# A change to a kernel

A Trainium2 kernel in Tile. Each change is traced through the code before it is run; then its result is given, and at the end why.

## The inputs

From the reference program:

~~~python
D_MODEL = 2048
BATCH = 1
SEQ = 512
DEPTH = 1
HEAD_DIM = 64
D_MIX = D_MODEL
SWA_HEADS = D_MIX // (2 * HEAD_DIM)
SWA_KV_HEADS = SWA_HEADS // 4
SB_HEADS = D_MIX // (2 * HEAD_DIM)
GQA_GROUP = SWA_HEADS // SWA_KV_HEADS
WINDOW = 128
BLOCK = 128
N_BUCKETS = 32
MAX_DISTANCE = 128
D_FF = 4 * D_MODEL
EPS = 1e-6
SWA_Q_W = SWA_HEADS * HEAD_DIM
SWA_KV_W = SWA_KV_HEADS * HEAD_DIM
SB_W = SB_HEADS * HEAD_DIM
D_IN = SWA_Q_W + 2 * SWA_KV_W + 3 * SB_W
D_CAT = SWA_Q_W + SB_W
kernel_name = "hymba_swa_sink_stickbreaking_sqrelu"
_drawn_inputs = setup_inputs
def setup_inputs(seed: int = 0) -> dict:
    key = jax.random.key(seed)
    ks = jax.random.split(key, 13)
    f32 = jnp.float32
    x = jax.random.normal(ks[0], (BATCH, SEQ, D_MODEL), f32)
    norm_attn_g = 1.0 + 0.02 * jax.random.normal(ks[1], (DEPTH, D_MODEL), f32)
    w_in = jax.random.normal(ks[2], (DEPTH, D_MODEL, D_IN), f32) * D_MODEL ** -0.5
    q_norm_g = 1.0 + 0.02 * jax.random.normal(ks[3], (DEPTH, HEAD_DIM), f32)
    k_norm_g = 1.0 + 0.02 * jax.random.normal(ks[4], (DEPTH, HEAD_DIM), f32)
    sinks = 0.5 * jax.random.normal(ks[5], (DEPTH, SWA_HEADS), f32)
    rel_bias = 0.5 * jax.random.normal(ks[6], (N_BUCKETS, SWA_HEADS), f32)
    swa_out_g = 1.0 + 0.02 * jax.random.normal(ks[7], (DEPTH, SWA_Q_W), f32)
    sb_out_g = 1.0 + 0.02 * jax.random.normal(ks[8], (DEPTH, SB_W), f32)
    w_out = jax.random.normal(ks[9], (DEPTH, D_CAT, D_MODEL), f32) * D_CAT ** -0.5
    norm_mlp_g = 1.0 + 0.02 * jax.random.normal(ks[10], (DEPTH, D_MODEL), f32)
    w_up = jax.random.normal(ks[11], (DEPTH, D_MODEL, D_FF), f32) * D_MODEL ** -0.5
    w_down = jax.random.normal(ks[12], (DEPTH, D_FF, D_MODEL), f32) * D_FF ** -0.5
    return {"x": x, "norm_attn_g": norm_attn_g, "w_in": w_in, "q_norm_g": q_norm_g,
            "k_norm_g": k_norm_g, "sinks": sinks, "rel_bias": rel_bias,
            "swa_out_g": swa_out_g, "sb_out_g": sb_out_g, "w_out": w_out,
            "norm_mlp_g": norm_mlp_g, "w_up": w_up, "w_down": w_down}
def setup_inputs(seed=0):
    import zlib
    import numpy as np
    out = dict(_drawn_inputs(seed))
    spreads = {}
    factors = {'q_norm_g': 4.68,
     'k_norm_g': 5.938,
     'sinks': 31.144,
     'swa_out_g': 76.833,
     'sb_out_g': 80.678,
     'norm_mlp_g': 14.3}
    for name, (base, spread) in spreads.items():
        noise = np.random.default_rng([zlib.crc32(name.encode()), seed]).standard_normal(out[name].shape)
        drawn = base * np.exp(spread * noise) if base else spread * noise
        out[name] = __import__('jax').numpy.asarray(drawn.astype(out[name].dtype))
    for name, factor in factors.items():
        out[name] = (out[name] * factor).astype(out[name].dtype)
    return out
~~~

## The kernel

This version passes the check below. Parts that the changes do not touch are left out, as marked.

~~~python
import math
from collections import deque
from contextlib import ExitStack
from functools import partial
import numpy as np
import concourse.bass as bass
import concourse.tile as tile
from concourse import mybir
from concourse._compat import with_exitstack
F32 = mybir.dt.float32
F32R = mybir.dt.float32r
AF = mybir.ActivationFunctionType
ALU = mybir.AluOpType
AX = mybir.AxisListType
PSUM = bass.MemoryType.PSUM
DRAM = bass.MemoryType.DRAM
P = 128
T = 512
NT = T // P
D = 2048
KD = D // P
DFF = 8192
DH = 64
NH = 16
NB = 32
QW, KVW, SBW = 1024, 256, 1024
O1, O2, O3, O4, O5 = QW, QW + KVW, QW + 2 * KVW, QW + 2 * KVW + SBW, QW + 2 * KVW + 2 * SBW
EPS = 1e-6
NEG = -1.0e30
RV = 384
LAG = 11
CHAIN = 3
LN_SCALE = 2.0 ** -44
def bias_select():
    max_exact = NB // 2
    d = np.arange(P)
    ratio = np.maximum(d, 1).astype(np.float32) / max_exact
    large = max_exact + (np.log(ratio) / math.log(128 / max_exact) * (NB - max_exact)).astype(np.int32)
    bucket = np.where(d < max_exact, d, np.minimum(large, NB - 1))
    e = np.zeros((NB + 1, RV), np.float32)
    for i in range(RV):
        dist = 255 - i
        if 0 <= dist < P:
            e[bucket[dist], i] = 1.0
        else:
            e[NB, i] = NEG
    return e
@with_exitstack
def hymba_layer(ctx: ExitStack, tc: tile.TileContext, x, norm_attn_g, w_in, q_norm_g, k_norm_g,
# ... lines 50 to 54 left out
    const = ctx.enter_context(tc.tile_pool(name="const", bufs=1))
    dram = ctx.enter_context(tc.tile_pool(name="dram", bufs=1, space=DRAM))
    wst = ctx.enter_context(tc.tile_pool(name="wst", bufs=4))
    whl = ctx.enter_context(tc.tile_pool(name="whl", bufs=4))
    sm = ctx.enter_context(tc.tile_pool(name="sm", bufs=4))
    pp = ctx.enter_context(tc.tile_pool(name="pp", bufs=4, space=PSUM))
    pa = ctx.enter_context(tc.tile_pool(name="pa", bufs=4, space=PSUM))
    odd, even, attn = ExitStack(), ExitStack(), ExitStack()
    big = {1: odd.enter_context(tc.tile_pool(name="big1", bufs=KD // 2)),
           0: even.enter_context(tc.tile_pool(name="big0", bufs=KD // 2))}
    edge = ctx.enter_context(tc.tile_pool(name="edge", bufs=1, side="right"))
    edge.tile([P, 120], F32, name="pad_right")
    once = attn.enter_context(tc.tile_pool(name="once", bufs=1, side="right"))
    qkp = attn.enter_context(tc.tile_pool(name="qkp", bufs=7, side="right"))
    vp = attn.enter_context(tc.tile_pool(name="vp", bufs=8, side="right"))
    wtp = attn.enter_context(tc.tile_pool(name="wtp", bufs=2, side="right"))
    wk = attn.enter_context(tc.tile_pool(name="wk", bufs=2, side="right"))
    def bank(name):
        return pa.tile([P, 512], F32, tag="pa", name=name)
    def split(st, hi, lo):
        cast = nc.scalar.copy(out=hi, in_=st)
        nc.vector.tensor_tensor(out=lo, in0=st, in1=hi.bitcast(F32), op=ALU.subtract)
        return cast
    def wchunk(load, name, perm=None):
        st = wst.tile([P, 2, 512], F32, tag="st", name=f"st_{name}")
        load(st)
        hi = whl.tile([P, 2, 512], F32R, tag="hi", name=f"hi_{name}")
        lo = whl.tile([P, 2, 512], F32R, tag="lo", name=f"lo_{name}")
        if perm is None:
            split(st, hi, lo)
        else:
# ... lines 86 to 90 left out
        return hi, lo
    last_in = [None]
    def cols(w, c0):
        v = w.rearrange("(k p) c -> p k c", p=P)
        def load(st, c):
            last_in[0] = nc.sync.dma_start(out=st, in_=v[:, 2 * c:2 * c + 2, c0:c0 + 512])
        return lambda c: partial(load, c=c)
    def mm3(ps, a, b, first, last):
        (ah, al), (bh, bl) = a, b
        nc.tensor.matmul(ps, ah, bh, start=first, stop=False)
        nc.tensor.matmul(ps, ah, bl, start=False, stop=False)
        nc.tensor.matmul(ps, al, bh, start=False, stop=last)
    ident = const.tile([P, P], F32, name="ident")
    nc.scalar.dma_start(out=ident, in_=eye)
    NG = 50
    gT = const.tile([P, NG], F32, name="gT")
    gin = wk.tile([16, P], F32, tag="wb", name="gin")
    nc.scalar.dma_start(out=gin, in_=norm_attn_g.rearrange("o (k p) -> (o k) p", p=P))
    xv = x.rearrange("(t p) c -> p t c", p=P)
    ss1 = const.tile([P, NT, 4], F32, name="ss1")
    hT = []
    kv_src = cols(w_in, O1)
    def xblock(n):
        xb = wtp.tile([P, NT, 512], F32, tag="wt", name=f"xb{n}")
        if n == 0:
            nc.sync.dma_start(out=xb[:, :, 0:256], in_=xv[:, :, 0:256])
            kv_parts.append(wchunk(kv_src(0), "kv0"))
            nc.sync.dma_start(out=xb[:, :, 256:512], in_=xv[:, :, 256:512])
        else:
            nc.sync.dma_start(out=xb, in_=xv[:, :, n * 512:(n + 1) * 512])
        return xb
    def xpose(n, xb):
        for kk in range(4):
            k = 4 * n + kk
            tr = bank(f"xt{k}")
            for t in range(NT):
                nc.tensor.transpose(tr[:, t * P:(t + 1) * P], xb[:, t, kk * P:(kk + 1) * P], ident)
            h = big[k % 2].tile([P, 2, T], F32R, tag="big", name=f"hT{k}")
            nc.scalar.mul(out=h[:, 0], in_=tr, mul=gT[:, k:k + 1])
            nc.vector.scalar_tensor_tensor(out=h[:, 1], in0=tr, scalar=gT[:, k:k + 1],
                                           in1=h[:, 0].bitcast(F32), op0=ALU.mult, op1=ALU.subtract)
            hT.append(h)
    def xsquares(n, xb):
        for t in range(NT):
            junk = wk.tile([P, 512], F32, tag="wd", name=f"jx{n}_{t}")
            nc.scalar.activation(out=junk, in_=xb[:, t], func=AF.Square, accum_out=ss1[:, t, n:n + 1])
    kv_parts = []
    gps = bank("gps")
    nc.tensor.transpose(gps[:, 0:16], gin, ident[0:16, 0:16])
    nc.vector.tensor_copy(out=gT[:, 0:16], in_=gps[:, 0:16])
    xbs = [xblock(0)]
    ps_kv = [pp.tile([P, 512], F32, tag="pp", name=f"ps_kv{m}") for m in range(4)]
    def kv_products(n, parts):
        for cc, (hi, lo) in enumerate(parts):
            for m in range(4):
                ms = slice(m * P, (m + 1) * P)
                for kk in range(2):
                    k = 4 * n + 2 * cc + kk
                    mm3(ps_kv[m], (hi[:, kk, ms], lo[:, kk, ms]), (hT[k][:, 0], hT[k][:, 1]), k == 0, k == KD - 1)
    for n in range(4):
        if n:
            kv_parts = [wchunk(kv_src(2 * n), f"kv{2 * n}")]
        if n + 1 < 4:
            xbs.append(xblock(n + 1))
        kv_parts.append(wchunk(kv_src(2 * n + 1), f"kv{2 * n + 1}"))
        xpose(n, xbs[n])
        if n + 1 < 4:
            kv_products(n, kv_parts)
        xsquares(n, xbs[n])
    graw = wk.tile([NG, P], F32, tag="wa", name="graw")
# ... lines 161 to 168 left out
    nc.tensor.transpose(gps2[:, 0:NG], graw, ident[0:NG, 0:NG])
    nc.vector.tensor_copy(out=gT[:, 16:NG], in_=gps2[:, 16:NG])
    nc.vector.tensor_scalar(out=gT[:, 48:49], in0=gT[:, 48:49], scalar1=0.125, scalar2=None, op0=ALU.mult)
    lnb = const.tile([P, 1], F32, name="lnb")
    nc.vector.memset(lnb, 0.5 * math.log(LN_SCALE))
    epsb = const.tile([P, 1], F32, name="epsb")
    nc.vector.memset(epsb, EPS * LN_SCALE)
    c15 = const.tile([P, 1], F32, name="c15")
    nc.vector.memset(c15, 1.5)
    ones2 = const.tile([P, 2], F32, name="ones2")
    nc.vector.memset(ones2, 1.0)
    bo32 = wk.tile([P, P], F32, tag="wb", name="bo32")
    nc.vector.memset(bo32, 0.0)
    for s in range(2):
        nc.vector.memset(bo32[s * DH:(s + 1) * DH, s * DH:(s + 1) * DH], 1.0 / DH)
    bo = const.tile([P, P], F32R, name="bo")
    nc.vector.tensor_copy(out=bo, in_=bo32)
    def rsqrt(ms, y, t1):
        nc.scalar.activation(out=y, in_=ms, func=AF.Ln, scale=LN_SCALE)
        nc.scalar.activation(out=y, in_=y, func=AF.Exp, scale=-0.5, bias=lnb)
        nc.scalar.square(out=t1, in_=y)
        nc.vector.tensor_tensor(out=t1, in0=ms, in1=t1, op=ALU.mult)
        nc.vector.tensor_scalar(out=t1, in0=t1, scalar1=-0.5, scalar2=1.5, op0=ALU.mult, op1=ALU.add)
        nc.vector.tensor_tensor(out=y, in0=y, in1=t1, op=ALU.mult)
    def rnorm(sums, n, r, name):
        ms = sm.tile([P, NT], F32, tag="ms", name=f"ms_{name}")
        t1 = sm.tile([P, NT], F32, tag="t1", name=f"t1_{name}")
        nc.vector.tensor_scalar(out=ms, in0=sums, scalar1=1.0 / n, scalar2=EPS, op0=ALU.mult, op1=ALU.add)
        rsqrt(ms, r, t1)
    def spread(r, dst, name):
        ps = bank(f"sp_{name}")
        for t in range(NT):
            nc.tensor.transpose(ps[:, t * P:(t + 1) * P], r[:, t:t + 1].broadcast_to([P, P]), ident)
        nc.vector.tensor_copy(out=dst, in_=ps)
    r1 = const.tile([P, NT], F32, name="r1")
    r1s = sm.tile([P, NT], F32, tag="rs", name="r1s")
    nc.vector.tensor_reduce(out=r1s, in_=ss1, axis=AX.X, op=ALU.add)
    rnorm(r1s, D, r1, "r1")
    rbc = once.tile([P, T], F32, name="rbc")
    spread(r1, rbc, "r1")
    kv_products(3, kv_parts)
    sel_sb = wk.tile([NB + 1, RV], F32, tag="wc", name="sel_sb")
    nc.scalar.dma_start(out=sel_sb, in_=sel)
    rb = const.tile([NB + 1, NH], F32, name="rb")
    nc.vector.memset(rb, 1.0)
    nc.scalar.dma_start(out=rb[0:NB], in_=rel_bias)
    sink = const.tile([P, NH], F32, name="sink")
# ... lines 216 to 218 left out
    rv = wk.tile([NH, RV], F32, tag="we", name="rv")
    nc.vector.tensor_copy(out=rv, in_=bps[0:NH, 0:RV])
    skew = dram.tile([NH, P, RV], F32, name="skew")
    nc.scalar.dma_start(out=skew, in_=rv.rearrange("h (o i) -> h o i", o=1).broadcast_to([NH, P, RV]))
    def bias_ap(h):
        a = skew[h]
        return bass.AP(tensor=a.tensor, offset=a.offset + P - 1, ap=[[RV - 1, P], [1, 2 * P]])
    chains, units, flight, clock = [], deque(), deque(), [0]
    def enqueue(pair_units):
        for u in pair_units:
            units.append((clock[0] + LAG, u))
    def pump():
        clock[0] += 1
        chains[:] = [g for g in chains if next(g, None) is not None]
        if clock[0] % 2:
            begun = bool(units) and units[0][0] <= clock[0]
            if begun:
                begin, end = units.popleft()[1]
                begin()
                flight.append(end)
            flight.append(None) if not begun and flight else None
        elif len(flight) > 1:
            end = flight.popleft()
            if flight[0] is None:
                flight.clear()
            end()
    def drain():
        while units or flight:
            pump()
    def group_T(src, name, evac, perm=None, after=None):
        ps, done = [pp.tile([P, 512], F32, tag="pp", name=f"ps_{name}{m}") for m in range(4)], []
        for c in range(KD // 2):
            hi, lo = wchunk(src(c), f"{name}{c}", perm)
            for m in range(4):
                ms = slice(m * P, (m + 1) * P)
                for kk in range(2):
                    k = 2 * c + kk
                    mm3(ps[m], (hi[:, kk, ms], lo[:, kk, ms]), (hT[k][:, 0], hT[k][:, 1]),
                        k == 0, k == KD - 1)
                if c == KD // 2 - 1:
                    done.append(evac(m, ps[m]))
                if m % 2:
                    pump()
# ... lines 262 to 264 left out
    def hilo(src, o):
        nc.scalar.copy(out=o[:, 0], in_=src)
        nc.gpsimd.tensor_tensor(out=o[:, 1], in0=src, in1=o[:, 0].bitcast(F32), op=ALU.subtract)
    def evacuated(ps, by, name):
        f = wk.tile([P, T], F32, tag="nf", bufs=4, name=f"f_{name}")
        nc.vector.scalar_tensor_tensor(out=f, in0=ps, scalar=by, in1=rbc, op0=ALU.mult, op1=ALU.mult)
        return f
    def normed(ps, gcol, name):
        qf = evacuated(ps, 1.0, name)
        o = qkp.tile([P, 2, T], F32R, tag="qk", name=f"hl_{name}")
        def chain():
            sq = wk.tile([P, T], F32, tag="wb", name=f"sq_{name}")
            nc.scalar.square(out=sq, in_=qf)
            sh = wk.tile([P, T], F32R, tag="wc", name=f"sh_{name}")
            nc.scalar.copy(out=sh, in_=sq)
            sl = wk.tile([P, T], F32R, tag="wd", name=f"sl_{name}")
            nc.vector.tensor_tensor(out=sl, in0=sq, in1=sh.bitcast(F32), op=ALU.subtract)
            for _ in range(CHAIN):
                yield True
            mp = bank(f"mp_{name}")
            nc.tensor.matmul(mp, bo, sh, start=True, stop=False)
            nc.tensor.matmul(mp, bo, sl, start=False, stop=True)
            y = wk.tile([P, T], F32, tag="wc", name=f"y_{name}")
            t1 = wk.tile([P, T], F32, tag="wd", name=f"qt_{name}")
            nc.scalar.activation(out=y, in_=mp, func=AF.Ln, scale=LN_SCALE, bias=epsb)
            nc.scalar.activation(out=y, in_=y, func=AF.Exp, scale=-0.5, bias=lnb)
            nc.scalar.square(out=t1, in_=y)
            nc.vector.scalar_tensor_tensor(out=t1, in0=mp, scalar=EPS, in1=t1, op0=ALU.add, op1=ALU.mult)
            nc.scalar.activation(out=t1, in_=t1, func=AF.Identity, scale=-0.5, bias=c15)
            nc.vector.scalar_tensor_tensor(out=qf, in0=qf, scalar=gT[:, gcol:gcol + 1], in1=y,
                                           op0=ALU.mult, op1=ALU.mult)
            nc.vector.tensor_tensor(out=qf, in0=qf, in1=t1, op=ALU.mult)
            hilo(qf, o)
        g = chain()
        next(g)
        chains.append(g)
        return o
    def scaled(ps, by, name):
        f = evacuated(ps, by, name)
        o = qkp.tile([P, 2, T], F32R, tag="qk", name=f"hl_{name}")
        hilo(f, o)
        return o
    oscr = dram.tile([2 * 8, P, T], F32, name="oscr")
    const.tile([P, 24], F32, name="pad_left")
    sm.tile([P, 32], F32, tag="pad", bufs=1, name="pad_small")
    S = [once.tile([P, T], F32, name=f"S{b}") for b in range(2)]
    def finish_o(av, branch, c, keep=False):
        if c == 0:
            nc.scalar.square(out=S[branch], in_=av)
        else:
            sq = wk.tile([P, T], F32, tag="we", name=f"osq{branch}_{c}")
            nc.scalar.square(out=sq, in_=av)
            nc.gpsimd.tensor_tensor(out=S[branch], in0=S[branch], in1=sq, op=ALU.add)
        if keep:
            return parts(av, branch, c)
        o = wk.tile([P, T], F32, tag="we", name=f"o{branch}_{c}")
        nc.scalar.copy(out=o, in_=av)
        nc.sync.dma_start(out=oscr[8 * branch + c], in_=o)
        return None
    def parts(src, branch, c):
        g = gT[:, 32 + 8 * branch + c:33 + 8 * branch + c]
        o = big[branch].tile([P, 2, T], F32R, tag="big", name=f"ohl{branch}_{c}")
        nc.scalar.mul(out=o[:, 0], in_=src, mul=g)
        nc.vector.scalar_tensor_tensor(out=o[:, 1], in0=src, scalar=g, in1=o[:, 0].bitcast(F32),
                                       op0=ALU.mult, op1=ALU.subtract)
        return o
    def fetch(branch, c):
        f = wk.tile([P, T], F32, tag="we", name=f"of{branch}_{c}")
        nc.sync.dma_start(out=f, in_=oscr[8 * branch + c])
        return parts(f, branch, c)
    def kv_evac(m, ps):
        if m < 2:
            return normed(ps, 49, f"k{m}")
        return evacuated(ps, 1.0, f"v{m}")
    kT0, kT1, vf0, vf1 = [kv_evac(m, ps_kv[m]) for m in range(4)]
    kT = [kT0, kT1]
    va = [vp.tile([P, KVW], F32, tag="v", name=f"va{t}") for t in range(NT)]
    def va_turn():
        yield True
        for t in range(NT):
            tr = bank(f"vt{t}")
            for m, f in enumerate((vf0, vf1)):
                nc.tensor.transpose(tr[:, m * P:(m + 1) * P], f[:, t * P:(t + 1) * P], ident)
            nc.vector.tensor_copy(out=va[t], in_=tr[:, 0:KVW])
    chains.append(va_turn())
    def swa_pair(g, m, q, turned):
        c = 4 * g + m
        k = kT[g]
        heads = (8 * g + m, 8 * g + m + 4)
        bias = []
        def load_bias():
            bias.append(wk.tile([P, 2, 2 * P], F32, tag="bias", bufs=4, name=f"bias{c}"))
            with tc.issue_after(last_in[0].ins):
                for s in range(2):
                    nc.sync.dma_start(out=bias[0][:, s], in_=bias_ap(heads[s]))
        prs_of = {}
        def scores(hf):
            sc = [bank(f"sc{c}_{hf}{s}") for s in range(2)]
            for nn in range(2):
                n = 2 * hf + nn
                k0 = max(n - 1, 0) * P
                o0 = nn * 256 if n else P
                for a, b in ((0, 0), (0, 1), (1, 0)):
                    for s in range(2):
                        rows = slice(s * DH, (s + 1) * DH)
                        nc.tensor.matmul(sc[s][:, o0:o0 + 256], q[rows, a, n * P:(n + 1) * P],
                                         k[rows, b, k0:k0 + 256],
                                         start=(a == 0 and b == 0), stop=(a == 1))
            return sc
        def softmax(hf, sc):
            prs = []
            bt = bias[0]
            for s in range(2):
                h = heads[s]
                pr = wk.tile([P, 2, 256], F32, tag=("wa", "wb")[s], name=f"pr{c}_{hf}{s}")
                scv = sc[s].rearrange("p (n k) -> p n k", n=2)
                if hf == 0:
                    nc.gpsimd.memset(pr[:, 0, 0:P], NEG)
                    nc.vector.tensor_tensor(out=pr[:, 0, P:], in0=scv[:, 0, P:], in1=bt[:, s, P:], op=ALU.add)
                    nc.vector.tensor_tensor(out=pr[:, 1], in0=scv[:, 1], in1=bt[:, s], op=ALU.add)
                else:
                    nc.vector.tensor_tensor(out=pr, in0=scv,
                                            in1=bt[:, s:s + 1].broadcast_to([P, 2, 256]), op=ALU.add)
                mx = sm.tile([P, 2], F32, tag="mx", name=f"mx{c}_{hf}{s}")
                nc.vector.tensor_reduce(out=mx, in_=pr, axis=AX.X, op=ALU.max)
                nm = sm.tile([P, 2], F32, tag="nm", name=f"nm{c}_{hf}{s}")
                nc.vector.tensor_scalar(out=nm, in0=mx, scalar1=sink[:, h:h + 1], scalar2=-1.0,
                                        op0=ALU.max, op1=ALU.mult)
                den = sm.tile([P, 2], F32, tag="den", name=f"den{c}_{hf}{s}")
                es = sm.tile([P, 2], F32, tag="es", name=f"es{c}_{hf}{s}")
                for nn in range(2):
                    nc.scalar.activation(out=pr[:, nn], in_=pr[:, nn], func=AF.Exp, bias=nm[:, nn:nn + 1],
                                         accum_out=den[:, nn:nn + 1])
                nc.scalar.activation(out=es, in_=nm, func=AF.Exp, bias=sink[:, h:h + 1])
                nc.vector.tensor_tensor(out=den, in0=den, in1=es, op=ALU.add)
                nc.vector.reciprocal(out=den, in_=den)
                for nn in range(2):
                    nc.gpsimd.tensor_scalar(out=pr[:, nn], in0=pr[:, nn], scalar1=den[:, nn:nn + 1],
                                            scalar2=1.0, op0=ALU.mult, op1=ALU.mult)
                prs.append(pr)
            return prs
        def turn(hf, prs):
            b0 = 1 if hf == 0 else 0
            f0 = 0 if hf == 0 else 3 * P
            for s in range(2):
                tr = bank(f"ptr{c}_{hf}{s}")
                prf = prs[s].rearrange("p n k -> p (n k)")
                for b in range(b0, 4):
                    nc.tensor.transpose(tr[:, b * P:(b + 1) * P], prf[:, b * P:(b + 1) * P], ident)
                nc.vector.tensor_copy(out=turned[m][:, s, f0:f0 + (4 - b0) * P], in_=tr[:, b0 * P:])
        def begin(hf):
            if hf == 0:
                load_bias()
            prs_of[hf] = softmax(hf, scores(hf))
        def end(hf):
            if hf == 0:
                turned[m] = wtp.tile([P, 2, 7 * P], F32, tag="wt", name=f"pt{c}")
            turn(hf, prs_of.pop(hf))
            if hf == 0 or m % 2 == 0:
                return
            for s in range(2):
                kv = slice((2 * g + s) * DH, (2 * g + s + 1) * DH)
                av = bank(f"av{c}_{s}")
                for j in (0, 2, 1, 3):
                    n = min(256, T - j * P)
                    for r in range(2):
                        nc.tensor.matmul(av[r * DH:(r + 1) * DH, j * P:j * P + n], va[j][:, kv],
                                         turned[m - 1 + r][:, s, j * 256:j * 256 + n],
                                         start=(j == 0), stop=(j == 3))
                finish_o(av, 0, 4 * g + 2 * s + m // 2)
        return [(partial(begin, hf), partial(end, hf)) for hf in range(2)]
    qperm = (lambda st: st.rearrange("p (s m d) -> p m s d", s=2, m=4, d=DH),
             lambda st: st.rearrange("p (m s d) -> p m s d", s=2, m=4, d=DH))
    for g in range(2):
        qs = group_T(cols(w_in, 512 * g), f"qa{g}_", lambda m, ps, g=g: normed(ps, 48, f"q{g}{m}"), perm=qperm)
        turned = {}
        for m in range(4):
            enqueue(swa_pair(g, m, qs[m], turned))
    def v_group(o):
        ps = [pp.tile([P, 512], F32, tag="pp", name=f"ps_v{o}{t}") for t in range(NT)]
        src = cols(w_in, O5 + 512 * o)
        vs = []
        for c in range(KD // 2):
            hi, lo = wchunk(src(c), f"v{o}_{c}")
            for t in range(NT):
# ... lines 450 to 453 left out
                if c == KD // 2 - 1:
                    v = vp.tile([P, 512], F32, tag="v", name=f"v{o}_{t}")
                    nc.scalar.mul(out=v, in_=ps[t], mul=r1[:, t:t + 1])
                    vs.append(v)
                if t % 2:
                    pump()
        return vs
    def sb_pair(c, q, k, vs, keep):
        wt, ws_of = [], {}
        def scores(i):
            wn = max((i + 1) * P, 256)
            sc = [bank(f"z{c}_{i}{s}") for s in range(2)]
            for a, b in ((0, 0), (0, 1), (1, 0)):
                for s in range(2):
                    rows = slice(s * DH, (s + 1) * DH)
                    nc.tensor.matmul(sc[s][:, 0:wn], q[rows, a, i * P:(i + 1) * P], k[rows, b, 0:wn],
                                     start=(a == 0 and b == 0), stop=(a == 1))
            return sc
        def weights(i, sc):
            w = (i + 1) * P
            dg = slice(i * P, (i + 1) * P)
            ws = []
            for s in range(2):
                z = sc[s][:, 0:w]
                a = wk.tile([P, 512], F32, tag=("wa", "wc")[s], name=f"a{c}_{i}{s}")[:, 0:w]
                b = wk.tile([P, 512], F32, tag=("wb", "wd")[s], name=f"b{c}_{i}{s}")[:, 0:w]
                nc.scalar.activation(out=a, in_=z, func=AF.Abs)
                nc.scalar.activation(out=a, in_=a, func=AF.Exp, scale=-1.0)
                nc.scalar.activation(out=a, in_=a, func=AF.Ln, bias=1.0)
                nc.vector.scalar_tensor_tensor(out=b, in0=z, scalar=0.0, in1=a, op0=ALU.max, op1=ALU.add)
                nc.gpsimd.affine_select(out=b[:, dg], in_=b[:, dg], pattern=[[-1, P]], compare_op=ALU.is_gt,
                                        fill=0.0, base=0, channel_multiplier=1)
                nc.vector.tensor_tensor_scan(out=a[:, ::-1], data0=ones2[:, 0:1].broadcast_to([P, w]),
                                             data1=b[:, ::-1], initial=0.0, op0=ALU.mult, op1=ALU.add)
                nc.vector.tensor_tensor(out=b, in0=z, in1=a, op=ALU.subtract)
                nc.gpsimd.affine_select(out=b[:, dg], in_=b[:, dg], pattern=[[-1, P]], compare_op=ALU.is_gt,
                                        fill=NEG, base=0, channel_multiplier=1)
                nc.scalar.activation(out=b, in_=b, func=AF.Exp)
                ws.append(b)
            return ws
        def turn(i, ws):
            w = (i + 1) * P
            for s in range(2):
                tr = bank(f"wtr{c}_{i}{s}")
                for j in range(i + 1):
                    nc.tensor.transpose(tr[:, j * P:(j + 1) * P], ws[s][:, j * P:(j + 1) * P], ident)
                nc.vector.tensor_copy(out=wt[s][:, 0:i + 1, i * P:w],
                                      in_=tr[:, 0:w].rearrange("p (j q) -> p j q", q=P))
        def begin(i):
            ws_of[i] = weights(i, scores(i))
        def end(i):
            if i == 0:
                wt.extend(wtp.tile([P, 4, 512], F32, tag="wt", name=f"wt{c}_{s}") for s in range(2))
            turn(i, ws_of.pop(i))
            if i < 3:
                return
            av = bank(f"bv{c}")
            cc = c % 4
            for j in range(4):
                for s in range(2):
                    nc.tensor.matmul(av[s * DH:(s + 1) * DH, j * P:],
                                     vs[j][:, (2 * cc + s) * DH:(2 * cc + s + 1) * DH],
                                     wt[s][:, j, j * P:], start=(j == 0), stop=(j == 3))
            o = finish_o(av, 1, c, keep)
            if o is not None:
                ohl[1, c] = o
        return [(partial(begin, i), partial(end, i)) for i in range(4)]
    ohl = {}
    def fetch_a(c):
        if c:
            ohl[0, c - 1] = fetch(0, c - 1)
    qkv = w_in[:, O3:O5].rearrange("(k p) (s c) -> p k s c", p=P, s=2)
    for o in range(2):
        vs = v_group(o)
        for hq in range(2):
            qd = 2 * o + hq
            def src(c, qd=qd):
                def load(st):
                    for kk in range(2):
                        nc.sync.dma_start(out=st[:, kk].rearrange("p (s c) -> p s c", s=2),
                                          in_=qkv[:, 2 * c + kk, :, qd * 256:(qd + 1) * 256])
                return load
            q0, q1, k0, k1 = group_T(src, f"qk{qd}_",
                                     lambda m, ps, qd=qd: scaled(ps, 0.125 if m < 2 else 1.0, f"b{qd}{m}"),
                                     after=fetch_a if qd == 3 else None)
            for pr, (q, k) in enumerate(((q0, k0), (q1, k1))):
                c = 2 * qd + pr
                enqueue(sb_pair(c, q, k, vs, keep=(qd == 3)))
    def branch_scale(b):
        ps = bank(f"rs{b}")
        for t in range(NT):
            nc.tensor.matmul(ps[:, 2 * t:2 * t + 2], S[b][:, t * P:(t + 1) * P], ones2, start=True, stop=True)
        r = const.tile([P, NT], F32, name=f"rb{b}")
        rnorm(ps[:, 0:2 * NT].rearrange("p (t o) -> p t o", o=2)[:, :, 0], QW, r, f"b{b}")
        return r
    wo = w_out.rearrange("(k p) n -> p k n", p=P)
    ascr = dram.tile([4, P, NT, 512], F32, name="ascr")
    def out_group(b, n, evac, ahead=None, between=None, within=None):
        ps = [pp.tile([P, 512], F32, tag="pp", name=f"ps_o{b}{n}{t}") for t in range(NT)]
        for c2 in range(4):
            def load(st, c2=c2):
                nc.sync.dma_start(out=st, in_=wo[:, 8 * b + 2 * c2:8 * b + 2 * c2 + 2, n * 512:(n + 1) * 512])
            hi, lo = wchunk(load, f"o{b}{n}{c2}")
            if ahead:
                ahead(c2)
            for t in range(NT):
                ts = slice(t * P, (t + 1) * P)
# ... lines 561 to 566 left out
                if t % 2:
                    pump()
                if within and (c2, t) == (1, 1):
                    within()
            if between and c2 in (1, 2):
                between(c2 - 1)
    def fetch_two(b):
        def ahead(c2):
            for c in (2 * c2, 2 * c2 + 1):
                if (b, c) not in ohl:
                    ohl[b, c] = fetch(b, c)
        return ahead
    rs, xs_of = {}, {}
    def evac_a(n, t, ps):
        xs = xs_of.pop(t)
        nc.vector.scalar_tensor_tensor(out=xs, in0=ps, scalar=rs[0][:, t:t + 1], in1=xs, op0=ALU.mult, op1=ALU.add)
        nc.sync.dma_start(out=ascr[n, :, t], in_=xs)
    def ahead_a(n, fetching):
        def ahead(c2):
            if fetching:
                fetching(c2)
            if c2 == 2:
                for t in range(NT):
                    xs_of[t] = wk.tile([P, 512], F32, tag="bias", bufs=4, name=f"xs{n}{t}")
                    nc.sync.dma_start(out=xs_of[t], in_=xv[:, t, n * 512:(n + 1) * 512])
        return ahead
    def scale_a():
        rs[0] = branch_scale(0)
    for n in range(4):
        out_group(0, n, evac_a, within=scale_a if n == 0 else None, ahead=ahead_a(n, fetch_two(0) if n == 0 else fetch_two(1) if n == 3 else None))
    drain()
    even.close()
    HP = T // 2
    KP = KD // 2
    G = DFF // 256
    x2scr = dram.tile([4, P, NT, 512], F32, name="x2scr")
    ss2 = const.tile([P, NT, 4], F32, name="ss2")
    rp = const.tile([P, NT], F32, name="rp")
# ... lines 605 to 608 left out
    def begin_b(c2):
        if c2 == 1:
            rs[1] = branch_scale(1)
            attn.close()
            for k in range(6):
                hp[k] = mlp.enter_context(tc.tile_pool(name=f"h2_{k}", bufs=1, side="right"))
            pools["sp"] = mlp.enter_context(tc.tile_pool(name="sp", bufs=2, side="right"))
            pools["xw"] = tail.enter_context(tc.tile_pool(name="xw", bufs=4, side="right"))
    h2 = {}
    xts = {}
    def evac_b(n, t, ps):
        xt = pools["xw"].tile([P, 512], F32, tag="xt", name=f"x2_{n}{t}")
# ... lines 621 to 623 left out
        xs = pools["xw"].tile([P, 512], F32, tag="xs", bufs=5, name=f"xs2_{n}{t}")
        nc.scalar.activation(out=xs, in_=xt, func=AF.Square, accum_out=ss2[:, t, n:n + 1])
        xts[n, t] = xt, xs
        if n == 0:
            if t < NT - 1:
                return
            ms = sm.tile([P, NT], F32, tag="ms", name="ms_rp")
# ... lines 631 to 638 left out
    def turn_x2(n, kk, banks):
        k = 2 * n + kk
        hq = (pools["aba"] if k == KP - 1 else pools["xw"]).tile([P, 8, HP], F32, tag="a" if k == KP - 1 else "hq",
                                                                 bufs=1, name=f"hq{k}")
        trs, gains = [], [gT[:, 16 + 2 * k + r:17 + 2 * k + r] for r in range(2)]
        for r in range(2):
            tr = banks.tile([P, 512], F32, tag="pa" if banks is pa else "pp", name=f"x2t{k}{r}")
            c0 = (2 * kk + r) * P
            for t in range(NT):
                nc.tensor.transpose(tr[:, t * P:(t + 1) * P], xts[n, t][:, c0:c0 + P], ident)
            trs.append(tr.rearrange("p (b t) -> p b t", b=2))
            nc.scalar.mul(out=hq[:, 1:3] if r else hq[:, 0::7], in_=trs[r], mul=gains[r])
        hi = hp[k].tile([P, 7, HP], F32R, name=f"h2h{k}", tag=f"h{k}")
        lo = hp[k].tile([P, 7, HP], F32R, name=f"h2l{k}", tag=f"l{k}")
# ... lines 653 to 657 left out
    wu = w_up.rearrange("(k p) c -> p k c", p=P)
    raws, sums, parts_u, last_sum = {}, {}, {}, [None]
    def u_load(i):
        if i < G * KP // 2:
            g, c = divmod(i, KP // 2)
            st = wst.tile([P, 4, 256], F32, tag="st", name=f"st_u{i}")
            nc.sync.dma_start(out=st, in_=wu[:, 4 * c:4 * c + 4, g * 256:(g + 1) * 256])
            raws[i] = st.rearrange("p (a k) (r c) -> p a (k r) c", a=2, r=2)
    def u_sums(i):
        if i < G * KP // 2:
            w = raws[i]
            s_ = pools["sp"].tile([P, 2, 4, P], F32, tag="s", name=f"s_u{i}")
            for o, a, b, op in ((s_[:, :, 0], w[:, :, 0], w[:, :, 2], ALU.add),
                                (s_[:, :, 2], w[:, :, 1], w[:, :, 0], ALU.subtract),
                                (s_[:, :, 1], s_[:, :, 0], w[:, :, 1], ALU.subtract),
                                (s_[:, :, 3], w[:, :, 3], s_[:, :, 1], ALU.subtract)):
                last_sum[0] = nc.gpsimd.tensor_tensor(out=o, in0=a, in1=b, op=op)
            sums[i] = s_
    def u_split(i):
        if i < G * KP:
            w = raws[i // 2][:, i % 2]
            hi = whl.tile([P, 7, P], F32R, tag="hi", name=f"hi_u{i}")
            lo = whl.tile([P, 7, P], F32R, tag="lo", name=f"lo_u{i}")
            parts_u[i] = hi, lo
            s_ = sums[i // 2][:, i % 2]
            split(w[:, 1:4], hi[:, 0:3], lo[:, 0:3])
            split(s_, hi[:, 3:7], lo[:, 3:7])
    U_PRODUCTS = ((0, 0, 0, 0), (2, 1, 1, 0), (1, 6, 3, 1), (3, 3, 2, 0), (5, 5, 2, 1), (4, 4, 1, 1), (6, 2, 3, 0))
    def u_products(i, ps):
        g, k = divmod(i, KP)
        (wh, wl), (hh, hl) = parts_u.pop(i), h2[k]
        begun = set()
        for a, b, n, half in U_PRODUCTS:
            o = ps[n][:, half * HP:(half + 1) * HP]
            first = k == 0 and n not in begun
            begun.add(n)
            nc.tensor.matmul(o, wh[:, a], hh[:, b], start=first, stop=False, skip_group_check=True)
            nc.tensor.matmul(o, wh[:, a], hl[:, b], start=False, stop=False, skip_group_check=True)
            nc.tensor.matmul(o, wl[:, a], hh[:, b], start=False, stop=(k == KP - 1), skip_group_check=True)
    ac = [dram.tile([7, P, 2, 4, HP], F32, name=f"ac{c}") for c in range(G // 4)]
    def u_finish(g, ps, ew):
        w, x_, y, z = [b.rearrange("p (h t) -> p h t", h=2) for b in ps]
        p1 = ew.tile([P, HP], F32, tag="p1", name=f"p1_{g}")
        e = ew.tile([P, 5, HP], F32, tag="e", name=f"e{g}")
        u = ew.tile([P, 2, HP], F32, tag="u", name=f"u{g}")
# ... lines 703 to 723 left out
        ah = ew.tile([P, 7, HP], F32R, tag="ah", name=f"ah{g}")
        al = ew.tile([P, 7, HP], F32R, tag="al", name=f"al{g}")
# ... lines 726 to 735 left out
    def u_step(i, ps, finishing):
        if i % 2 == 0:
            u_load(i // 2 + 4)
            u_sums(i // 2 + 2)
        u_split(i + 2)
        u_products(i, ps)
        if finishing is not None:
            next(finishing, None)
    def u_begin(c2):
        if c2 == 3:
            for i in range(4):
                u_load(i)
            u_sums(0)
            u_split(0)
            u_sums(1)
    for n in range(4):
        out_group(1, n, evac_b, ahead={0: begin_b, 3: u_begin}.get(n),
                  between=None if n == 0 else lambda kk, n=n: turn_x2(n - 1, kk, pa))
    u_split(1)
    odd.close()
    rwa = ctx.enter_context(tc.tile_pool(name="rwa", bufs=2))
    aba = pools["aba"] = ctx.enter_context(tc.tile_pool(name="aba", bufs=1))
    hp[6] = hp[7] = ctx.enter_context(tc.tile_pool(name="h67", bufs=1))
    def u_banks(g):
        pool, tag = ((pa, "pa"), (pp, "pp"))[g % 2]
        return [pool.tile([P, 512], F32, tag=tag, name=f"ps_u{g}{m}") for m in range(4)]
    ps = u_banks(0)
    for i in range(KP):
        if i in (1, 2):
            turn_x2(3, i - 1, pp)
        u_step(i, ps, None)
    q2 = const.tile([P, NT], F32, name="q2")
    t2 = const.tile([P, NT], F32, name="t2")
    nc.vector.tensor_reduce(out=q2, in_=ss2, axis=AX.X, op=ALU.add)
    nc.vector.tensor_scalar(out=t2, in0=q2, scalar1=1.0 / D, scalar2=EPS, op0=ALU.mult, op1=ALU.add)
    for _ in range(2):
# ... lines 772 to 775 left out
    ew = left.enter_context(tc.tile_pool(name="ew", bufs=1))
    NC = G // 4
    wd = w_down.rearrange("(g r p) n -> r p g n", r=2, p=P)
    raw, tsum, act, parts_d = {}, {}, {}, {}
    last_cast = [None]
    def d_products(cj):
        if cj:
            return (("P1", 0, "B11", 0, False), ("P5", 3, "T1", 2, False), ("P7", 5, "T3", 3, False),
                    ("P6", 4, "T2", 1, False), ("P2", 1, "B21", 0, True), ("P3", 6, "B22", 2, True),
                    ("P4", 2, "T4", 3, True))
        return (("P1", 0, "B11", 0, False), ("P3", 6, "B22", 1, False), ("P2", 1, "B21", 0, True),
                ("P5", 3, "T1", 2, False), ("P7", 5, "T3", 3, False), ("P6", 4, "T2", 1, False),
                ("P4", 2, "T4", 3, True))
    ORDER = [p[1] for p in d_products(1)]
    def d_load(cj, r):
        if cj < 2 * NC:
            c, j = divmod(cj, 2)
            for h in range(2):
                pool = rwa if (4 * cj + 2 * r + h) % 6 < 2 else rwb
                st = pool.tile([P, 2, 1024], F32, tag="rw", name=f"st_d{cj}{r}{h}")
                nc.sync.dma_start(out=st, in_=wd[1 - r, :, 4 * c + 2 * h:4 * c + 2 * h + 2,
                                                 j * 1024:(j + 1) * 1024])
                for n in range(2):
                    raw[cj, f"B{r + 1}{n + 1}", h] = st[:, :, n * 512:(n + 1) * 512]
    def d_act(c, i):
        if c < NC:
            if (c, i) not in act:
                act[c, i] = (aba if i == ORDER[0] else abb).tile([P, 2, 4, HP], F32R, tag="a", name=f"ad{c}{i}")
            nc.sync.dma_start(out=act[c, i].bitcast(F32), in_=ac[c][i])
    def d_sum(cj, name):
        if cj < 2 * NC:
            a, b = {"T1": ("B12", "B11"), "T2": ("B22", "T1"), "T3": ("B22", "B12"), "T4": ("B21", "T2")}[name]
            for h in range(2):
                pool, tag = (t3, "t3") if name == "T3" else (wst, "st")
                o = pool.tile([P, 2, 512], F32, tag=tag, name=f"{name}_{cj}{h}")
                nc.gpsimd.tensor_tensor(out=o, in0=raw[cj, a, h], in1=raw[cj, b, h], op=ALU.subtract)
                raw[cj, name, h] = o
    def d_split(q):
        if q < 14 * NC and (q, 0) not in parts_d:
            cj, s = divmod(q, 7)
            for h in range(2):
                hi = whl.tile([P, 2, 512], F32R, tag="hi", name=f"hi_d{q}{h}")
                lo = whl.tile([P, 2, 512], F32R, tag="lo", name=f"lo_d{q}{h}")
                last_cast[0] = split(raw[cj, d_products(cj)[s][2], h], hi, lo)
                parts_d[q, h] = hi, lo
    def d_take(q, banks):
        cj, s = divmod(q, 7)
        c, j = divmod(cj, 2)
        name, _, _, b, _ = d_products(cj)[s]
        last = c == NC - 1
        def column(n, tt, i):
            return 2 * j + n, 2 * i + tt
        def done(o, n, t):
            nc.sync.dma_start(out=out[t * P:(t + 1) * P, n * 512:(n + 1) * 512], in_=o)
        def onto(o, n, t):
            xt = x2p.tile([P, 512], F32, tag="x2", name=f"x2r{n}{t}")
            nc.sync.dma_start(out=xt, in_=x2scr[n, :, t])
            nc.vector.scalar_tensor_tensor(out=o, in0=xt, scalar=t2[:, t:t + 1], in1=o, op0=ALU.mult, op1=ALU.add)
        target = {"P1": "U2", "P6": "U2", "P5": "C22", "P7": "C22", "P2": "C11", "P3": "C12", "P4": "C21"}[name]
        n_, i_ = {"U2": (0, 0), "C22": (1, 1), "C11": (0, 0), "C12": (1, 0), "C21": (0, 1)}[target]
        for tt in range(2):
            o, ps = sums_d[target, j, tt], banks[b][tt]
            n, t = column(n_, tt, i_)
            if c == 0 and name not in ("P7", "P6"):
                nc.scalar.copy(out=o, in_=ps)
                if cj == 0 and name == "P5":
                    o = sums_d["C12", 0, tt]
                    nc.vector.tensor_tensor(out=o, in0=o, in1=ps, op=ALU.add)
            elif last and (name == "P2" or j and name in ("P3", "P4")):
                nc.vector.scalar_tensor_tensor(out=o, in0=ps, scalar=q2[:, t:t + 1], in1=o,
                                               op0=ALU.mult, op1=ALU.add)
# ... lines 847 to 853 left out
        for tt in range(2):
            if name == "P1":
                o = sums_d["C11", j, tt]
                nc.scalar.mul(out=o, in_=o, mul=q2[:, tt:tt + 1])
            if name == "P6" and j:
                d_last("C21", 1, tt, nc.gpsimd)
        if name == "P6" and j:
            for target in ("C12", "C22"):
                for tt in range(2):
                    d_last(target, 1, tt, nc.gpsimd, last_cast[0])
    def d_last(target, j, tt, by, behind=None):
        n_, i_ = {"C22": (1, 1), "C12": (1, 0), "C21": (0, 1)}[target]
        o, n, t = sums_d[target, j, tt], 2 * j + n_, 2 * i_ + tt
        by.tensor_tensor(out=o, in0=o, in1=sums_d["U2", j, tt], op=ALU.add)
        with tc.issue_after(behind.ins) if behind is not None else ExitStack():
            nc.scalar.mul(out=o, in_=o, mul=q2[:, t:t + 1])
        if not j or target == "C22":
            nc.sync.dma_start(out=out[t * P:(t + 1) * P, n * 512:(n + 1) * 512], in_=o)
    for g in range(1, G):
        finishing = u_finish(g - 1, ps, ew)
        ps = u_banks(g)
        for k in range(KP):
            if g == G - 1:
                if k == 1:
                    d_load(0, 0)
                    d_act(0, ORDER[0])
                elif k == 6:
                    d_split(0)
            u_step(g * KP + k, ps, finishing)
    finishing = u_finish(G - 1, ps, ew)
    mlp.close()
    rwb = ctx.enter_context(tc.tile_pool(name="rwb", bufs=4, side="right", reuse_waits="tile"))
    t3 = ctx.enter_context(tc.tile_pool(name="t3", bufs=2, side="right", reuse_waits="tile"))
    abb = ctx.enter_context(tc.tile_pool(name="abb", bufs=6, side="right", reuse_waits="tile"))
    sums_d = {}
    acc0 = [hp[6].tile([P, 3, 512], F32, tag=tag, name=f"acc_{tag}") for tag in ("h6", "l6", "h7", "l7")]
    for i, n in enumerate(("U2", "C12", "C22", "C11", "C21")):
        for tt in range(2):
            sums_d[n, 0, tt] = acc0[(2 * i + tt) // 3][:, (2 * i + tt) % 3]
    before = None
    for cj in range(2 * NC):
        c, j = divmod(cj, 2)
        if cj == 0:
            d_load(0, 1)
            for i in ORDER[1:]:
                act[0, i] = abb.tile([P, 2, 4, HP], F32R, tag="a", name=f"ad0{i}")
# ... lines 900 to 902 left out
        for s, (name, ai, _, b, more) in enumerate(d_products(cj)):
            q = 7 * cj + s
            late = cj == 0
            if cj == 0 and s == 0:
                with tc.issue_after(last_sum[0].ins):
                    d_sum(cj, "T1")
            if s == 0:
                d_load(cj + 1, 0)
            if s == late:
                d_sum(cj, "T3")
            elif s == 1 + late:
                d_sum(cj, "T2")
            elif s == 3 + late:
                d_sum(cj, "T4")
            elif s == 5:
                d_sum(cj + 1, "T1")
            if s == 2:
                d_load(cj + 1, 1)
            if j == 1 and s:
                d_act(c + 1, ORDER[s - 1])
            elif j == 0 and c and s == 0:
                d_act(c, ORDER[6])
            d_split(q + 1)
            if cj == 2 * NC - 1 and s == 4:
                d_split(q + 2)
            if before is not None:
                d_take(*before)
            if cj == 2 * NC - 1 and s >= 5:
                for target in (("C22", "C12"), ("C21",))[s - 5]:
                    for tt in range(2):
                        d_last(target, 0, tt, nc.vector)
            if q < 2:
                for _ in range((4, 3)[q]):
                    next(finishing, None)
            if not more:
                pool, tag = ((pa, "pa"), (pp, "pp"))[b // 2]
                banks[b] = [pool.tile([P, 512], F32, tag=tag, name=f"ps_d{q}{tt}") for tt in range(2)]
            a = act[c, ai]
            at_end = q == 14 * NC - 1
            for h, tt in sorted(((h, tt) for h in range(2) for tt in range(2)), key=lambda x: x[::-1] if at_end else x):
# ... lines 943 to 945 left out
                for kk in range(2):
                    al, ar = a[:, 0, 2 * h + kk, ts], a[:, 1, 2 * h + kk, ts]
                    first, end = h == 0 and kk == 0 and not more, h == 1 and kk == 1
                    nc.tensor.matmul(o, al, bh[:, kk], start=first, stop=False, skip_group_check=True)
                    nc.tensor.matmul(o, al, bl[:, kk], start=False, stop=False, skip_group_check=True)
                    nc.tensor.matmul(o, ar, bh[:, kk], start=False, stop=end, skip_group_check=True)
            before = q, banks
            if q == 2:
# ... lines 954 to 956 left out
                acc = ctx.enter_context(tc.tile_pool(name="acc", bufs=1, reuse_waits="tile"))
                x2p = ctx.enter_context(tc.tile_pool(name="x2p", bufs=4, reuse_waits="tile"))
                sums_d |= {(n, 1, tt): acc.tile([P, 512], F32, name=f"{n}_1{tt}")
                           for n in ("U2", "C22", "C11", "C12", "C21") for tt in range(2)}
    d_take(*before)
_INS = ['x', 'norm_attn_g', 'w_in', 'q_norm_g', 'k_norm_g', 'sinks', 'rel_bias', 'swa_out_g', 'sb_out_g',
        'w_out', 'norm_mlp_g', 'w_up', 'w_down']
def kernel(**inputs):
# ... lines 965 to 971 left out
    for name, a in given.items():
        arrays[f"in_{name}"] = a
        args.append(nc.dram_tensor(f"in_{name}", a.shape, mybir.dt.from_np(a.dtype), kind="ExternalInput").ap())
    args.append(nc.dram_tensor("out_0", (1, T, D), F32, kind="ExternalOutput").ap())
# ... lines 976 to 980 left out
~~~

## The check

Each version is built for the chip and then run in the instruction-level simulator with its race detector on. The run must end, and the outputs must be finite and agree with the reference within bounds. A version can fail by a data race, a semaphore race, a deadlock, NaN or inf, wrong values, a read of memory that it has not written, or a refusal by the build. The simulator fills memory that was never written with NaN and refuses most reads of bytes that still belong to an earlier tile. Tile gives a tile its slot at its first write; tiles of one tag take their slots in the order in which the code first writes them, while other ready work may be reordered; a deadlock over slots is found when the kernel is built.

## Change 1, to the kernel above

~~~diff
--- before.py
+++ after.py
@@ -30,6 +30,7 @@
 RV = 384
 LAG = 11
 CHAIN = 3
+DEEP = 2
 LN_SCALE = 2.0 ** -44
 def bias_select():
     max_exact = NB // 2
@@ -104,7 +105,7 @@
     nc.scalar.dma_start(out=ident, in_=eye)
     NG = 50
     gT = const.tile([P, NG], F32, name="gT")
-    gin = wk.tile([16, P], F32, tag="wb", name="gin")
+    gin = wk.tile([16, P], F32, tag="wb", bufs=3, name="gin")
     nc.scalar.dma_start(out=gin, in_=norm_attn_g.rearrange("o (k p) -> (o k) p", p=P))
     xv = x.rearrange("(t p) c -> p t c", p=P)
     ss1 = const.tile([P, NT, 4], F32, name="ss1")
@@ -132,7 +133,7 @@
             hT.append(h)
     def xsquares(n, xb):
         for t in range(NT):
-            junk = wk.tile([P, 512], F32, tag="wd", name=f"jx{n}_{t}")
+            junk = wk.tile([P, 512], F32, tag="wd", bufs=3, name=f"jx{n}_{t}")
             nc.scalar.activation(out=junk, in_=xb[:, t], func=AF.Square, accum_out=ss1[:, t, n:n + 1])
     kv_parts = []
     gps = bank("gps")
@@ -177,7 +178,7 @@
     nc.vector.memset(c15, 1.5)
     ones2 = const.tile([P, 2], F32, name="ones2")
     nc.vector.memset(ones2, 1.0)
-    bo32 = wk.tile([P, P], F32, tag="wb", name="bo32")
+    bo32 = wk.tile([P, P], F32, tag="wb", bufs=3, name="bo32")
     nc.vector.memset(bo32, 0.0)
     for s in range(2):
         nc.vector.memset(bo32[s * DH:(s + 1) * DH, s * DH:(s + 1) * DH], 1.0 / DH)
@@ -237,7 +238,7 @@
                 begin()
                 flight.append(end)
             flight.append(None) if not begun and flight else None
-        elif len(flight) > 1:
+        elif len(flight) > DEEP:
             end = flight.popleft()
             if flight[0] is None:
                 flight.clear()
@@ -273,11 +274,11 @@
         qf = evacuated(ps, 1.0, name)
         o = qkp.tile([P, 2, T], F32R, tag="qk", name=f"hl_{name}")
         def chain():
-            sq = wk.tile([P, T], F32, tag="wb", name=f"sq_{name}")
+            sq = wk.tile([P, T], F32, tag="wb", bufs=3, name=f"sq_{name}")
             nc.scalar.square(out=sq, in_=qf)
             sh = wk.tile([P, T], F32R, tag="wc", name=f"sh_{name}")
             nc.scalar.copy(out=sh, in_=sq)
-            sl = wk.tile([P, T], F32R, tag="wd", name=f"sl_{name}")
+            sl = wk.tile([P, T], F32R, tag="wd", bufs=3, name=f"sl_{name}")
             nc.vector.tensor_tensor(out=sl, in0=sq, in1=sh.bitcast(F32), op=ALU.subtract)
             for _ in range(CHAIN):
                 yield True
@@ -285,7 +286,7 @@
             nc.tensor.matmul(mp, bo, sh, start=True, stop=False)
             nc.tensor.matmul(mp, bo, sl, start=False, stop=True)
             y = wk.tile([P, T], F32, tag="wc", name=f"y_{name}")
-            t1 = wk.tile([P, T], F32, tag="wd", name=f"qt_{name}")
+            t1 = wk.tile([P, T], F32, tag="wd", bufs=3, name=f"qt_{name}")
             nc.scalar.activation(out=y, in_=mp, func=AF.Ln, scale=LN_SCALE, bias=epsb)
             nc.scalar.activation(out=y, in_=y, func=AF.Exp, scale=-0.5, bias=lnb)
             nc.scalar.square(out=t1, in_=y)
@@ -376,7 +377,7 @@
             bt = bias[0]
             for s in range(2):
                 h = heads[s]
-                pr = wk.tile([P, 2, 256], F32, tag=("wa", "wb")[s], name=f"pr{c}_{hf}{s}")
+                pr = wk.tile([P, 2, 256], F32, tag=("wb", "wd")[s], bufs=3, name=f"pr{c}_{hf}{s}")
                 scv = sc[s].rearrange("p (n k) -> p n k", n=2)
                 if hf == 0:
                     nc.gpsimd.memset(pr[:, 0, 0:P], NEG)
@@ -476,7 +477,7 @@
             for s in range(2):
                 z = sc[s][:, 0:w]
                 a = wk.tile([P, 512], F32, tag=("wa", "wc")[s], name=f"a{c}_{i}{s}")[:, 0:w]
-                b = wk.tile([P, 512], F32, tag=("wb", "wd")[s], name=f"b{c}_{i}{s}")[:, 0:w]
+                b = wk.tile([P, 512], F32, tag=("wb", "wd")[s], bufs=3, name=f"b{c}_{i}{s}")[:, 0:w]
                 nc.scalar.activation(out=a, in_=z, func=AF.Abs)
                 nc.scalar.activation(out=a, in_=a, func=AF.Exp, scale=-1.0)
                 nc.scalar.activation(out=a, in_=a, func=AF.Ln, bias=1.0)
~~~

### Trace

1. Hunks in order.
 - `DEEP = 2` is a new constant.
 - `gin`, `bo32`, `sq` and the stick-breaking `b` (s=0) get `bufs=3` on tag "wb" of pool `wk`.
 - `junk`, `sl`, `qt` (t1) and `b` (s=1) get `bufs=3` on tag "wd".
 - `pump` ends a unit only when `len(flight) > DEEP`, formerly `> 1`.
 - `softmax`'s `pr` moves from tags ("wa","wb") to ("wb","wd"), `bufs=3`.
 - "wa", "wc" (2 slots each) and PSUM tag "pa" (4 banks) are unaltered.

2. Space. "wb" and "wd" each gain one 2048 B tile, 4096 B per partition.
 - Attention phase, bytes: const about 1920, wst 16384, whl 32768, sm 1024, big 65536, edge 480, once 6144, qkp 28672, vp 16384, wtp 16384, wk 36864 + 4096. The total is 226656.
 - Start of the MLP phase, printed pools: const + wst + whl + sm 52096, rwa 16384, aba 8192, h67 28672, edge 480, six h2 pools 86016, sp 8192, xw 26624. This is also 226656.
 - The Trainium skill's SBUF page gives 224 KiB active (229376 B) and about 208 KiB after the descriptor scratch. The MLP phase, which the change leaves alone, already passes above the second figure, so that carveout is not the limit here. The new peak equals an existing one and stays under 229376. Space closes.

3. Does `flight.clear()` drop an unfinished end? With DEEP=2 a list such as [e1, None, e2] would lose e2. That takes exactly one odd clock without a begin.
 - Each `group_T` and `v_group` call pumps 16 times. Units are enqueued at clock 16 (ready 27), 32 (43), 64 (75), 80 (91), 112 (123) and 128 (139), 8 units each.
 - Begins fall on 27..41, 43..57, 75..89, 91..105, 123..137 and 139..153. The gaps 59..73 and 107..121 are long: two Nones follow, then the clear. No [e, None, e] arises.
 - The last end runs at 158. `ahead(3)` of `out_group(0, 3)` follows pump 158, so `ohl[1, 7]` exists by then. This closes.

4. Which tiles live longer? `q` and `k` are read in `scores`, inside `begin`, whose clocks do not move. `va` is last read by clock 62, before `v_group(1)` writes its tiles at about 95. The `pt`/`wt` tiles are first written in `end`, whose order is unchanged. In `wk`, only `pr` and `b` live longer. At a begin, two older units are unfinished, so three sets are needed, and "wb" and "wd" have three slots. That leaves none for other users of those tags. Are there any while units are in flight?

5. There are: the q chains of group g=1. Clocks near the end of that `group_T` call:
 - 27: begin u0. 29: begin u1. 30: `len(flight)` is 2, not > 2, so u0 is not ended.
 - Last chunk: evac m=0 and m=1 (`normed`), pump 31 (begin u2), evac m=2 and m=3, pump 32 (end u0).
 - Each `normed` runs its chain to the first `yield`, writing sq ("wb"), sh ("wc") and sl ("wd"). `CHAIN = 3` lets chains 0 and 1 continue at pump 33, chains 2 and 3 at pump 34.
 - Pump 33: mp0, mp1 with their y and qt, then begin u3. Pump 34: mp2, mp3, then end u1.

6. First-write orders from there (B = pr s=0, A = pr s=1):
 - "wb" (3): B0 B1 sq0 sq1 B2 sq2 sq3 B3
 - "wd" (3): A0 A1 sl0 sl1 A2 sl2 sl3 qt0 qt1 A3
 - "wc" (2): sh0 sh1 sh2 sh3 y0 y1
 - "pa" (4): sc2_0 sc2_1 ptr0_0 ptr0_1 mp0 mp1 sc3_0 sc3_1 mp2 mp3 ptr1_0 ptr1_1

7. Run, letting every ready instruction go ahead of blocked ones.
 - "wd" holds A0, A1, sl0. sl1 waits.
 - u0's `turn` has its two banks and needs only B0 and A0, so it runs and frees both. sl1 takes A0's slot and sq1 is then free.
 - mp0 and mp1 take the ptr0 banks. `nc.tensor.matmul(mp, bo, sl, start=False, stop=True)` frees sl0 and sl1, and the matmul before it frees sh0 and sh1.
 - A2 and sl2 take those "wd" slots. "wd" now holds A1, A2, sl2. B2 is written, so sc2_0 and sc2_1 are free.
 - sc3_0 and sc3_1 are next in "pa" and take both free banks. "pa" now holds mp0, mp1, sc3_0, sc3_1.
 - sq2 is free once sl2 is written. sq3 takes that slot. "wb" holds B1, B2, sq3.

8. Can anything advance from there?
 - sl3 needs a "wd" slot. A1 is freed by u1's `turn` (needs ptr1 banks), A2 by a later turn, sl2 by mp2 (needs a bank).
 - sq3 is freed only after `nc.vector.tensor_tensor(out=sl, in0=sq, ...)` of chain 3, which is sl3 itself. So B3 gets no "wb" slot, and sc3_0 keeps its bank.
 - A3 stands behind sl3, qt0 and qt1 in "wd", so sc3_1 keeps its bank.
 - mp0 and mp1 are still to be read by Ln into y and by the `scalar_tensor_tensor` into qt. y0 stands behind sh2 and sh3 in "wc", and those are freed only by mp2 and mp3. qt0 also stands behind sl3. So mp0 and mp1 keep their banks.
 - mp2 and ptr1 are therefore without a bank. The circle is closed: sl3 → mp2 or ptr1 → a bank → B3, A3 or y0/qt0 → sl3 or mp2.

9. Does the same bookkeeping wrongly condemn the version before? There u0 ends at 30 and u1 at 32. "wd" holds only sl and qt tiles, so sl2 and sl3 take the slots freed by mp0 and mp1. sq3 is then free, and A3 gets its slot beside A2. The other `pr` goes into "wa" beside pr2, so both sc3 banks are freed and mp2 follows. No circle forms, so the method separates the two versions.

10. Other places, briefly. `gin`, `junk` and `bo32` come before any unit, and "wb"/"wd" are otherwise free then. In the stick-breaking phase no `normed` chains exist, and three `b` sets fit three slots, while `a` in "wa"/"wc" dies within `begin`. The omitted lines of `group_T` and `v_group` come after the evacuations or hold the products and evacuation condition. None of the printed tag orders rests on them.

11. Weighing. Space, the flight bookkeeping and the later reads close. The sharing of "wd" and "wb" between three-deep `pr` tiles and the long-lived `sl` of the second q group gives a slot cycle that follows from first-write order, whatever the order of ready work. It should be met when the kernel is built, before any value exists. The forecast is a deadlock over slots.

Verdict before the run: it deadlocks (chance of passing: 7 in 100).

### Result

The version deadlocked.

~~~text
DeadlockException: Deadlock detected!
Tile bias5_2222 (needed by I-2223, InstDMACopy from kernel.py::360) is waiting for a slot of tag 'bias' of pool 'wk' (bufs=4); all of that tag's slots are held by bias1_1370, bias2_1626, bias3_1832, bias4_2010.
Tile pr1_10_1526 (needed by I-1527, InstTensorTensor from kernel.py::387) is waiting for a slot of tag 'wb' of pool 'wk' (bufs=3); all of that tag's slots are held by pr0_10_1290, pr1_00_1387, sq_q13_1445.
Tile sl_q13_1449 (needed by I-1450, InstTensorTensor from kernel.py::282) is waiting for a slot of tag 'wd' of pool 'wk' (bufs=3); all of that tag's slots are held by pr0_11_1305, pr1_01_1404, sl_q12_1434.
Tile mp_q12_1568 (needed by I-1569, InstMatmult from kernel.py::286) is waiting for a slot of tag 'pa' of pool 'pa' (bufs=4); all of that tag's slots are held by mp_q10_1484, mp_q11_1498, sc1_10_1512, sc1_11_1513.
Tile y_q10_1487 (needed by I-1489, InstActivation from kernel.py::290) is waiting for a slot of tag 'wc' of pool 'wk' (bufs=2); all of that tag's slots are held by sh_q12_1432, sh_q13_1447.
Tile f_b00_2909 (needed by I-2910, InstTensorScalarPtr from kernel.py::271) is waiting for a slot of tag 'nf' of pool 'wk' (bufs=4); all of that tag's slots are held by f_q10_1346, f_q11_1361, f_q12_1427, f_q13_1442.
Tile ps_qk1_0_2947 (needed by I-2958, InstMatmult from kernel.py::101) is waiting for a slot of tag 'pp' of pool 'pp' (bufs=4); all of that tag's slots are held by ps_qk0_0_2300, ps_qk0_1_2301, ps_qk0_2_2302, ps_qk0_3_2303.
Tile hi_qk1_4_3078 (needed by I-3080, InstTensorCopy from kernel.py::76) is waiting for a slot of tag 'hi' of pool 'whl' (bufs=4); all of that tag's slots are held by hi_qk1_0_2954, hi_qk1_1_2985, hi_qk1_2_3016, hi_qk1_3_3047.
Tile st_v1_0_3333 (needed by I-3334, InstDMACopy from kernel.py::97) is waiting for a slot of tag 'st' of pool 'wst' (bufs=4); all of that tag's slots are held by st_qk1_4_3075, st_qk1_5_3106, st_qk1_6_3171, st_qk1_7_3236.
[cut]
~~~

## Trying a fix

Step 8 found this circle: `sl_q13` waits behind `pr0_11`, `pr1_01` and `sl_q12` in "wd"; `mp_q12` has no "pa" bank; `y_q10` waits behind `sh_q12` and `sh_q13`. Moving `sl` and `qt` into "wa", which `pr` left, separates them from three-deep units.

~~~diff
--- before.py
+++ after.py
@@ -279,5 +279,5 @@
             sh = wk.tile([P, T], F32R, tag="wc", name=f"sh_{name}")
             nc.scalar.copy(out=sh, in_=sq)
-            sl = wk.tile([P, T], F32R, tag="wd", bufs=3, name=f"sl_{name}")
+            sl = wk.tile([P, T], F32R, tag="wa", name=f"sl_{name}")
             nc.vector.tensor_tensor(out=sl, in0=sq, in1=sh.bitcast(F32), op=ALU.subtract)
             for _ in range(CHAIN):
@@ -287,5 +287,5 @@
             nc.tensor.matmul(mp, bo, sl, start=False, stop=True)
             y = wk.tile([P, T], F32, tag="wc", name=f"y_{name}")
-            t1 = wk.tile([P, T], F32, tag="wd", bufs=3, name=f"qt_{name}")
+            t1 = wk.tile([P, T], F32, tag="wa", name=f"qt_{name}")
             nc.scalar.activation(out=y, in_=mp, func=AF.Ln, scale=LN_SCALE, bias=epsb)
             nc.scalar.activation(out=y, in_=y, func=AF.Exp, scale=-0.5, bias=lnb)
~~~

"wa" then carries sl0 sl1 sl2 sl3 qt0 qt1 in two slots, as "wd" did originally; mp0 and mp1 free slots for sl2 and sl3. Each sq is then released, B3 and A3 get slots, and the sc3 banks pass to mp2 and mp3. No space is added. The remaining risk is `sq` among three-deep `pr` tiles in "wb", though u0's turn frees B0 for sq2, and a hidden later fault. A pass is likely. Chance of passing: 87 in 100.

The patched version passed the check.

The pass confirms that keeping the chains' `sl` and `qt` out of the tags that `pr` now uses breaks the circle, with every unit still two begins deep. It cures the fault for the check and adds no instruction. It gives up the third slot that the change had given those tiles. Keeping the window units at the old threshold in `pump` would be another way to try, at the cost of their depth. The separate need of each moved line was not tested, and the patched version was not run on a chip.

## Why change 1 failed

The rule comes from the check's description: tiles of one tag are first written in code order, so a tile that waits also holds back the later tiles of its tag, and a circle of such waits is a deadlock when the kernel is built. Before the change, earlier ends and a "wd" without `pr` protected these lines. The passing run shows that a "wd" without the chains' tiles is enough at the new depth.

On a chip. The build stops while the instructions are being ordered, so no program exists and nothing reaches a chip.

The trace in hindsight. The forecast was right, and steps 5 to 8 decided it: their predicted holders in "wb", "wd", "pa" and "wc" agree with the message. Clocks 30 to 34 recount correctly, as do both 226656 sums. Step 10 is false in "or hold the products and evacuation condition": in `v_group` the condition `if c == KD // 2 - 1:` is printed, and what the hidden lines hold is a guess. The first result settles the doubt whether reordered ready work could escape. The pass of the patched version, which keeps `DEEP = 2` and the slot counts of "wb" and "wd", bears out that the space closes and that the stick-breaking phase of step 10 runs with three `b` sets.

To carry over. When a change keeps software-pipelined tiles alive longer or moves them into tags shared with another chain, write out each tag's and bank's first-write order where the two overlap and check that every awaited slot is in the end freed by work that does not itself wait for that slot.
